# A change to a kernel

A Trainium2 kernel in raw Bass. Each change is traced through the code before it is run; then its result is given, and at the end why.

## The inputs

From the reference program:

~~~python
D_MODEL = 1024
BATCH = 1
SEQ = 256
DEPTH = 1
CTX_LEN = 256
GRID_W = 64
EPS = 1e-6
N_MOD = 9
D_FF = 2816
M_HEADS = 4
M_HD = 128
M_W = M_HEADS * M_HD
CONV_W = 3
CHUNK = 128
POOL_WINDOWS = (2, 4, 8, 16)
POOL_GROUPS = len(POOL_WINDOWS)
POOL_W = 512
POOL_GW = POOL_W // POOL_GROUPS
MIX_W = M_W + POOL_W
M_COLS = 3 * M_W + 4 * M_HEADS
IN_COLS = M_COLS + POOL_W
DEPTH_2 = 2
CHUNK_2 = 64
Q_BLOCK = 128
N_BRANCHES = 3
BRANCH_WIDTH = 512
SB_HEADS = 8
SB_HEAD_DIM = BRANCH_WIDTH // SB_HEADS
CONV_CHANNELS = BRANCH_WIDTH
CONV_WIDTH = 31
GLA_HEADS = 4
GLA_KEY_DIM = BRANCH_WIDTH // 2
GLA_VALUE_DIM = BRANCH_WIDTH
GLA_HEAD_K = GLA_KEY_DIM // GLA_HEADS
GLA_HEAD_V = GLA_VALUE_DIM // GLA_HEADS
GLA_GATE_RANK = 16
GLA_GATE_TAU = 16.0
NORM_EPS = 1e-6
IN_WIDTHS = (
    BRANCH_WIDTH, BRANCH_WIDTH, BRANCH_WIDTH,
    2 * CONV_CHANNELS,
    GLA_KEY_DIM, GLA_KEY_DIM, GLA_VALUE_DIM,
    GLA_VALUE_DIM,
    GLA_GATE_RANK,
    N_BRANCHES * D_MODEL,
)
def setup_inputs(seed=0):
    out = dict(first_inputs(seed))
    for name, value in second_inputs(seed + 1).items():
        if name != "x":
            out[name + "_2"] = value
    return out
def setup_inputs(seed=0):
    import zlib
    import numpy as np
    out = dict(_drawn_inputs(seed))
    spreads = {}
    factors = {'conv_b': 3.141,
     'i_bias': 6.059,
     'head_norm': 2.898,
     'conv_ln_b_2': 5.466,
     'gla_b_alpha_2': 8.0}
    for name, (base, spread) in spreads.items():
        noise = np.random.default_rng([zlib.crc32(name.encode()), seed]).standard_normal(out[name].shape)
        drawn = base * np.exp(spread * noise) if base else spread * noise
        out[name] = __import__('jax').numpy.asarray(drawn.astype(out[name].dtype))
    for name, factor in factors.items():
        out[name] = (out[name] * factor).astype(out[name].dtype)
    return out
~~~

## The kernel

This version passes the check below. Parts that the changes do not touch are left out, as marked.

~~~python
from contextlib import ExitStack
import numpy as np
import concourse.bass as bass
from concourse import mybir
F32 = mybir.dt.float32
F32R = mybir.dt.float32r
U16 = mybir.dt.uint16
ALU = mybir.AluOpType
ACT = mybir.ActivationFunctionType
AX = mybir.AxisListType.X
D, T, FF = 1024, 256, 2816
EPS = 1e-6
# ... lines 13 to 26 left out
NCOL = _at
# ... lines 28 to 66 left out
MODS = (0, 2, 1, 3, 6, 7, 8, 9, 4, 5, 12, 13, 10, 11, 14, 15, 16, 17)
# ... lines 68 to 80 left out
class Tables:
    def __init__(self, I):
        self.I = I
        self.units, self.subs, self.spent = [], [], []
        self.bank, self.uses, self.turn = {}, [0] * 8, 0
# ... lines 86 to 89 left out
        self.slot, self.due, self.before, self.holder = [], [], [], [None] * NSPL
# ... lines 91 to 105 left out
    def place(self):
# ... lines 107 to 109 left out
        if s in self.guard:
            kind, key, due, _ = self.guard.pop(s)
# ... lines 112 to 137 left out
        bank = self.dealt.get(key, bank)
        b = self.turn % 8 if bank is None else bank
        self.bank[key] = (b, self.uses[b])
# ... lines 141 to 164 left out
    def rows(self, src, n, chunk=None):
        w = src.shape[1]
        self.unit([(slice(0, n * w), n, src.rearrange("(k p) n -> p k n", p=128))], min(1024, n * w), max(1, n * w // 1024), chunk)
    def cols(self, w, c, width):
# ... lines 169 to 175 left out
    def mod(self, nb, bank=None):
# ... lines 177 to 193 left out
    def settle(self, bank=None):
# ... lines 195 to 241 left out
    def walk(self):
        I = self.I
# ... lines 244 to 340 left out
    def beside(self, g):
# ... lines 342 to 345 left out
        if g == 3:
            self.product(("v", "c"), 2, lambda: self.cols(w, 512, 512))
            self.product(("gin", "c"), 1, lambda: self.cols(w, 1536, 128))
        if g == 4:
            self.product(("u", "c"), 2, lambda: self.cols(w, 0, 512))
# ... lines 351 to 360 left out
    def latent(self):
        w = self.I["w_in"]
        self.product(("v", "x"), 2, lambda: self.cols(w, 512, 512))
        self.product(("og",), 2, lambda: self.cols(w, 1024, 512))
# ... lines 365 to 367 left out
        self.product(("gin", "x"), 1, lambda: self.cols(w, 1536, 128))
        self.product(("u", "x"), 2, lambda: self.cols(w, 0, 512))
        self.take("gi", "x")
        self.take("gf", "x")
        self.product(("pu",), 2, lambda: self.cols(w, 1552, 512))
# ... lines 373 to 395 left out
    def mixer(self, l):
        w = self.I["w_in_2"][l]
        put = lambda name, banks, c, width: self.product((name, l), banks, lambda: self.cols(w, c, width))
# ... lines 399 to 433 left out
        self.take("var", l, bank=turn(5))
# ... lines 435 to 449 left out
class Memory:
    def __init__(self, nc, stack, I, out):
        self.nc, self.I, self.out = nc, I, out
# ... lines 453 to 457 left out
        self.free = [sem(f"bank_free{i}") for i in range(8)]
        self.dve, self.act = sem("dve_step"), sem("act_step")
        self.pair_hi, self.xt_done = sem("pair_hi_done"), sem("xt_half_done")
        self.sil_done, self.sumsq, self.rstd, self.normed, self.x_new = (sem(n) for n in (
            "silu_done", "sumsq_done", "rstd_done", "normed_done", "x_half_new"))
        self.ld_cols, self.ld_ident, self.ld_x, self.ld_ctx, self.ld_sel = (sem(f"ld_{n}") for n in ("cols", "ident", "x", "ctx", "sel"))
# ... lines 464 to 485 left out
        self.eps_set, self.head_sum, self.head_root, self.conv_root = (sem(n) for n in ("eps_set", "head_sum", "head_root", "conv_root"))
# ... lines 487 to 496 left out
    def place(self):
# ... lines 498 to 508 left out
        self.cols, o = self.at(o, "cols", [128, NCOL + 3])
# ... lines 510 to 597 left out
        self.S, o = self.at(o, "S", [128, 8, 2, 129])
# ... lines 599 to 643 left out
    def place_mixer(self, o):
# ... lines 645 to 651 left out
        self.hst2, o = self.at(o, "hst2", [128, 4, 8])
        self.gv, o = self.at(o, "gv", [128, 2, 512])
        self.uC, o = self.at(o, "uC", [128, 4, 286])
# ... lines 655 to 668 left out
class Sync:
    def __init__(self, m, e):
        for u, sources in enumerate(m.t.units):
# ... lines 672 to 690 left out
            for part, n, src in sources:
# ... lines 692 to 695 left out
                e.dma_start(dst, src).then_inc(m.raw_in[u % NRAW], 16)
# ... lines 697 to 705 left out
class Pool:
    def __init__(self, m, e):
        self.m, self.e, self.t = m, e, m.t
        self.nstat, self.nsum, self.nfloor, self.nmean, self.nconv = 8, 16, 0, 0, 0
        I, t = m.I, m.t
        bias = lambda k: I["b_mod"][0:1, MODS[k] * 512:MODS[k] * 512 + 512]
        e.wait_ge(m.dve, 1)
        for k in range(2):
            e.dma_start(m.brow[0:2, k, :], bias(k).partition_broadcast(2)).then_inc(m.ld_bmod[k], 16)
        for k in range(2, 18):
# ... lines 716 to 719 left out
            if k == 12:
                e.dma_start(m.gb[:, :], I["gate_b"]).then_inc(m.ld_gate, 16)
                e.dma_start(m.wk[:, :, :], I["w_k"].rearrange("h d e -> d h e")).then_inc(m.ld_gate, 16)
                e.wait_ge(m.normed, 12)
# ... lines 724 to 743 left out
            if k < EARLY:
                e.dma_start(m.brow[0:2, k % 2, :], bias(k).partition_broadcast(2)).then_inc(m.ld_bmod[k % 2], 16)
            else:
# ... lines 747 to 749 left out
                e.dma_start(m.brow[0:1, k % 2, :], bias(k)).then_inc(m.ld_bmod[k % 2], 16)
# ... lines 751 to 764 left out
        for l in range(2):
            for j in range(3):
# ... lines 767 to 769 left out
                if j != 1:
                    floor = self.spread()
# ... lines 772 to 815 left out
    def rooted(self, o, mean, done):
# ... lines 817 to 819 left out
        e.tensor_tensor(o, mean, m.cols[:, NCOL:NCOL + mean.shape[-1]], ALU.pow).then_inc(done, 1)
# ... lines 821 to 824 left out
    def spread(self):
        m, e = self.m, self.e
        st, fl = self.stat(), self.stat()
        self.squared()
        self.squared()
        e.tensor_scalar(st[:, 2:4], st[:, 0:2], EPS, None, ALU.add).then_inc(m.mean_done, 1)
        self.rooted(st[:, 4:6], st[:, 2:4], m.pool_rstd)
        e.tensor_scalar(fl[:, 0:2], st[:, 0:2], 4 * EPS, 4 * EPS * EPS, ALU.mult, ALU.add).then_inc(m.floor_done, 1)
        self.nfloor += 1
        return fl
    def last(self, keys, res, renorm, late=False, floor=None):
        m, e = self.m, self.e
        st = [self.stat() for _ in range(2)]
# ... lines 838 to 841 left out
        for i in range(2):
# ... lines 843 to 846 left out
            e.tensor_scalar(st[i][:, 4:5], st[i][:, 1:2], st[i][:, 0:1], EPS / res ** 2 if floor is None else floor[:, i:i + 1],
# ... lines 848 to 851 left out
    def both(self, st, res, renorm):
        m = self.m
        for i in range(2):
            self.added(st[i], EPS / res ** 2)
# ... lines 856 to 858 left out
    def normalize(self):
        s = self.stat()
        self.added(s, EPS)
        self.rooted(s[:, 3:4], s[:, 4:5], self.m.pool_rstd)
class Tensor:
# ... lines 864 to 879 left out
    def evacuated(self, *key):
        b, n = self.t.bank[key]
        self.e.wait_ge(self.m.free[b], n + 1)
# ... lines 883 to 955 left out
    def turned(self, key, half, src):
        bank, full = self.bank(*key, half)
        for c in range(4):
            k = 4 * half + c
            ins = self.e.transpose(bank[:, c * 128:c * 128 + 128], src[:, k * 128:k * 128 + 128], self.m.ident[:, :])
        ins.then_inc(full, 1)
    def shape_z(self, key, i):
        m = self.m
        for half in range(2):
            self.nn += 1
            self.e.wait_ge(m.normed, self.nn)
# ... lines 967 to 982 left out
    def own(self, s, i):
        if s in (0, 2) and self.source[i]:
            self.evacuated(*self.source[i], s // 2)
        elif s in (0, 2):
            self.e.wait_ge(self.m.xt_done, self.ready[i] - (s == 0))
# ... lines 988 to 993 left out
        bank, full = self.bank("mod", nb)
# ... lines 995 to 1028 left out
        bank, full = self.bank("mod2", nb, 0)
# ... lines 1030 to 1035 left out
    def ffn(self, f, xT, shape, ahead, lead, tail, spots):
        m, e = self.m, self.e
        hTh, hTl = m.ffn[min(f, 2)][:2]
        self.product([("up", f, 0), ("up", f, 1)], xT, 2, 4, 2, 512, self.own, lead=lead, hooks={(0, spots[0]): lambda: shape(1)})
# ... lines 1040 to 1071 left out
    def first_block(self):
# ... lines 1073 to 1077 left out
        for half in range(2):
            for i in range(2):
                e.wait_ge(m.normed, 2 * i + half + 1)
# ... lines 1081 to 1098 left out
        self.own(2, 0)
        self.own(2, 1)
# ... lines 1101 to 1121 left out
        bank, full = self.bank("kt", i)
# ... lines 1123 to 1134 left out
    def beside(self, g):
# ... lines 1136 to 1140 left out
        if g == 3:
            self.product([("v", "c")], cT, 2, 4, 2, 512, lambda s, i: self.own(s, 2 + i))
# ... lines 1143 to 1161 left out
    def latent(self):
        m, e = self.m, self.e
        xT = (m.xTh, m.xTl)
        self.product([("v", "x"), ("og",)], xT, 2, 4, 2, 512, self.own, lead=6, hooks={(0, 5): lambda: self.shape_z(("sh1", 1), 1)})
# ... lines 1166 to 1189 left out
        bank, full = self.bank("TO", "x")
# ... lines 1191 to 1201 left out
        bank, full = self.bank("AO")
# ... lines 1203 to 1229 left out
        bank, full = self.bank("AV", k)
# ... lines 1231 to 1249 left out
    def mixer(self, l):
        m, e = self.m, self.e
        xT = (m.xTh, m.xTl)
        self.product([("gate0", l), ("gate5", l)], xT, 2, 4, 2, 512, self.own, lead=8,
# ... lines 1254 to 1265 left out
        bank, full = self.bank("la", l)
# ... lines 1267 to 1271 left out
        def values(p):
            b, _ = self.t.bank["bo", l, p // 2]
# ... lines 1274 to 1293 left out
        def scores(p):
# ... lines 1295 to 1298 left out
            for i, n in ((0, 256), (1, 128)):
                for x, (bank, _) in enumerate(pair):
# ... lines 1301 to 1366 left out
        self.product([("gate4", l)], xT, 2, 4, 2, 512, self.idle, between={0: lambda: averaged(1, "var")})
# ... lines 1368 to 1401 left out
class Scalar:
    def __init__(self, m, e):
# ... lines 1404 to 1407 left out
        e.dma_start(m.cols[:, 0:NCOL], m.I["cols"]).then_inc(m.ld_cols, 16)
# ... lines 1409 to 1416 left out
    def own(self):
        self.na += 1
        self.e.wait_ge(self.m.act, self.na)
    def fill(self):
# ... lines 1421 to 1441 left out
        elif q in t.paired:
            for k in range(8):
                a = t.gains[q][0] + k
                ins = e.activation(wh[:, k, :], raw[:, k, :], ACT.Copy, scale=m.cols[:, a:a + 1])
            ins.then_inc(m.whi_done, 1)
        else:
            a, n = t.gains[q]
            for k in range(n):
                c = slice(k * width // n, (k + 1) * width // n)
                ins = e.activation(wh[:, c], raw[:, c], ACT.Copy, scale=m.cols[:, a + k:a + k + 1])
# ... lines 1452 to 1460 left out
    def stream(self, nsub, lead=0, spot=1, before=None, then=None, between={}, each=None):
        if lead:
            ahead = self.used + self.pending
            self.force(ahead + min(lead, spot + 2))
            before()
            self.force(ahead + lead)
            if then:
                then()
            for _ in range(self.pending + lead):
                self.use()
            self.pending = 0
        for u in range(lead, nsub):
            self.force(self.used + 1)
            self.use()
            if u in between:
                between[u]()
            if each:
                each()
    def filled(self, *key):
        b, n = self.t.bank[key]
        self.e.wait_ge(self.m.full[b], n + 1)
        return self.m.psum[b], self.m.free[b]
    def evacuated(self, *key):
        b, n = self.t.bank[key]
        self.e.wait_ge(self.m.free[b], n + 1)
# ... lines 1486 to 1488 left out
    def hi(self, dst, src):
        self.n.pair += 1
        self.e.activation(dst, src, ACT.Copy).then_inc(self.m.pair_hi, 1)
    def square(self, ss, src, scale=1.0):
# ... lines 1493 to 1495 left out
        self.e.activation(self.m.junk[:, 0:src.shape[-1]], src, ACT.Square, scale=scale, accum_out=ss).then_inc(self.m.sumsq, 1)
    def shift(self, key, half, j, s, xTh, i):
        m, e = self.m, self.e
        sc, sh, k = m.gcol[:, j, s, :], m.modc[:, j, 0, s, :], 4 * half
        bank, free = self.filled(*key, half)
# ... lines 1501 to 1503 left out
        for c in range(4):
            ins = e.activation(full[:, c, :], bank[:, c * 128:c * 128 + 128], ACT.Identity,
                               scale=sc[:, k + c:k + c + 1], bias=sh[:, k + c:k + c + 1])
# ... lines 1507 to 1519 left out
    def gained(self, key, i):
        for half in range(2):
            bank, _ = self.filled(*key, half)
            self.hi(self.m.xTh[:, 4 * half:4 * half + 4, i * 128:i * 128 + 128], bank[:, :].rearrange("p (c n) -> p c n", c=4))
    def normalize(self, x, z, ready=None, loaded=None):
# ... lines 1525 to 1534 left out
        for half in range(2):
            c = slice(half * 512, half * 512 + 512)
            e.activation(z[:, c], x[:, c], ACT.Copy, scale=st[:, 3:4]).then_inc(m.normed, 1)
    def renormalize(self, x, z, ready, between):
# ... lines 1539 to 1546 left out
        for half in range(2):
            c = slice(half * 512, half * 512 + 512)
            e.activation(z[:, c], x[:, c], ACT.Copy, scale=st[:, 3:4]).then_inc(m.normed, 1)
# ... lines 1550 to 1563 left out
    def words(self, f, g):
        m, e = self.m, self.e
        hTh, _, words, _, _, turned = m.hidden(f)[:6]
# ... lines 1567 to 1573 left out
    def gate(self, f, g, sil, rs=None):
        m, e = self.m, self.e
        for i in range(2):
            bank, _ = self.filled("up", f, g, i)
            if g >= 2:
                self.evacuated("up", f, g - 2, i)
            e.activation(sil[:, 2 * (g % 2) + i, :], bank[:, 0:256], ACT.Silu, scale=1.0 if rs is None else rs[:, i:i + 1]).then_inc(m.sil_done, 1)
    def ffn(self, f, scaled, renorm, ahead, lead, tail, spot, fills):
# ... lines 1582 to 1589 left out
        def scales():
            nonlocal rs
            st, _ = self.stat(), self.stat()
# ... lines 1593 to 1597 left out
        self.stream(8, lead=lead, spot=spot, before=before, then=scales if scaled else None)
# ... lines 1599 to 1611 left out
    def last(self, nsub, keys, res, renorm, ahead, tail, fills, late=False, between={}):
        m, e = self.m, self.e
        pre, weighed, new, norm, shaped, new1, norm1 = FILLS[fills]
        st = [self.stat() for _ in range(2)]
        def weigh(half, i):
            bank, _ = self.filled(*keys[half][i])
# ... lines 1618 to 1652 left out
        bank, free = self.filled("up", f, g, 0)
# ... lines 1654 to 1658 left out
    def hide_rows(self, f, g):
        m, e = self.m, self.e
        hg = m.first[3]
        for i in range(2):
            bank, _ = self.filled("up", f, g, i)
# ... lines 1664 to 1676 left out
    def first_block(self):
# ... lines 1678 to 1680 left out
        e.activation(m.sct[:, :, 0:2], m.cols[:, CV["c"]:CV["c"] + 16].rearrange("p (k s) -> p k s", s=2), ACT.Silu).then_inc(m.c_silu, 1)
        e.wait_ge(m.ld_ctx, 16)
        st = [self.stat() for _ in range(2)]
# ... lines 1684 to 1686 left out
        for i in range(2):
            self.n.rstd += 1
            e.wait_ge(m.rstd, self.n.rstd)
            for half in range(2):
                c = slice(half * 512, half * 512 + 512)
                e.activation(m.zc[:, i, c], m.xc[:, i, c], ACT.Copy, scale=st[i][:, 3:4]).then_inc(m.normed, 1)
# ... lines 1693 to 1698 left out
        self.stream(8, between={5: lambda: self.hide("c", 0)})
# ... lines 1700 to 1708 left out
        st = [self.stat() for _ in range(2)]
        for u in range(2 * NG):
            self.force(self.used + 1)
            if u == NG - 1:
                for i in range(2):
                    bank, _ = self.filled("dn", "c", 0, 0, i)
# ... lines 1715 to 1718 left out
        def post(i):
            bank, _ = self.filled("dn", "c", 0, 1, i)
# ... lines 1721 to 1736 left out
    def log_gates(self, part, R):
# ... lines 1738 to 1742 left out
        self.own()
        e.activation(t1, t1, ACT.Exp, scale=-1.0).then_inc(m.act, 1)
        self.own()
        e.activation(t1, t1, ACT.Ln, bias=1.0).then_inc(m.lf_log, 1)
    def context_gates(self):
        m, e = self.m, self.e
        e.wait_ge(m.po_dve, 1)
        for c in range(2):
            cs = slice(c * 128, c * 128 + 128)
            ins = e.activation(m.Rc[:, 1, cs], m.Rc[:, 5, cs], ACT.Exp, bias=m.mst[:, 5 + c:6 + c])
# ... lines 1753 to 1758 left out
    def keys(self, tiles, kt):
        for n, i in enumerate(tiles):
            bank, free = self.filled("kt", i)
            self.e.activation(kt[:, n, :], bank[:, :], ACT.Copy, scale=float(128) ** -0.5).then_inc(free, 1)
# ... lines 1763 to 1778 left out
    def latent(self):
        m, e = self.m, self.e
        self.stream(8, lead=6, spot=5, before=lambda: self.shape(("sh1", 1), 1, 0, m.xTh))
# ... lines 1782 to 1788 left out
        self.stream(4, between={0: lambda: self.log_gates("x", m.Rx), 1: self.latent_conv, 3: self.decays})
# ... lines 1790 to 1793 left out
        for h in range(4):
            bank, _ = self.filled("qk", h)
# ... lines 1796 to 1807 left out
        for k in range(8):
            row = k // 4 * 32 + k % 4
            bank, _ = self.filled("E", k)
            if k >= 4:
                self.filled("AV", k - 4)
            for i in range(2):
                ins = e.activation(m.E[:, k % 4, i * 128:i * 128 + 128], bank[:, i * 128:i * 128 + 128], ACT.Exp, bias=m.Cx[:, i, row:row + 1])
# ... lines 1815 to 1827 left out
        for h in range(2):
            bank, _ = self.filled("ho", "ml", h)
            self.hi(m.xTh[:, 2 * h:2 * h + 2, :].rearrange("p c n -> p (c n)"), bank[:, :])
        self.force(self.used + 6)
    def attended(self, k):
        m, e = self.m, self.e
        bank, free = self.filled("AV", k)
        e.wait_ge(m.den_done, k + 1)
        for i in range(2):
            ins = e.activation(m.fullb[:, i, k * 128:k * 128 + 128], bank[:, i * 256:i * 256 + 128], ACT.Copy, scale=m.den[:, k, 2 + i:3 + i])
        ins.then_inc(free, 1)
    def decays(self):
# ... lines 1840 to 1844 left out
        e.activation(m.PO[:, 3, :], m.PO[:, 3, :], ACT.Exp, scale=-1.0)
        for c in range(2):
            cs = slice(c * 128, c * 128 + 128)
            e.activation(m.PO[:, 1, cs], cm[:, cs], ACT.Exp, scale=-1.0, bias=m.mst[:, 2 + c:3 + c])
            ins = e.activation(m.PO[:, 5, cs], w[:, cs], ACT.Exp, bias=m.mst[:, 7 + c:8 + c])
# ... lines 1850 to 1855 left out
    def mixer(self, l):
# ... lines 1857 to 1859 left out
        def evac(o, func, *key, scale=1.0, cols=slice(0, 512)):
            bank, free = self.filled(*key)
            e.activation(o, bank[:, cols], func, scale=scale).then_inc(free, 1)
        self.stream(8, lead=8, spot=7, before=before)
# ... lines 1864 to 1869 left out
            evac(m.sg[:, 2 * i:2 * i + 2, :].rearrange("p c n -> p (c n)"), ACT.Sigmoid, "cg", l, i)
        self.stream(4)
        for name, o, scale in (("sq", m.qT, 64.0 ** -0.5), ("sk", m.kT, 1.0)):
            self.stream(4)
            for i in range(2):
                evac(o[:, 2 * i:2 * i + 2, :].rearrange("p c n -> p (c n)"), ACT.Copy, name, l, i, scale=scale)
        self.stream(4)
        for i in range(2):
            evac(m.sv[:, i, :], ACT.Copy, "sv", l, i)
        self.stream(1)
        self.stream(2)
        evac(m.gq[:, :, :].rearrange("p c n -> p (c n)"), ACT.Copy, "gq", l, 0, scale=64.0 ** -0.5)
        self.stream(4)
        for i in range(2):
            e.wait_ge(m.gv_done, 2 * l + i + 1)
            evac(m.gr[:, i, 0:256], ACT.Silu, "gvr", l, i, cols=slice(256, 512))
        self.stream(2)
        for i in range(2):
            evac(m.gr[:, i, 256:512], ACT.Silu, "gr", l, i, cols=slice(0, 256))
        e.preload_act_table_set("natural_log_exp_and_others")
        l1 = m.l1[:, :, :].rearrange("p t n -> p (t n)")
        bank, _ = self.filled("la", l)
        e.activation(l1, bank[:, :], ACT.Abs).then_inc(m.act, 1)
        self.own()
        e.activation(l1, l1, ACT.Exp, scale=-1.0).then_inc(m.act, 1)
        self.own()
        e.activation(l1, l1, ACT.Ln, bias=1.0).then_inc(m.la_ln, 1)
        step = [0]
        def values(h):
            if h % 4 == 3:
                bank, _ = self.filled("bo", l, h // 4)
                hp = h // 2
                self.hi(m.bT[0][0][:, hp - 1:hp + 1, :].rearrange("p c n -> p (c n)"), bank[:, :])
        def sticks(h):
            e.wait_ge(m.stick_mm, 8 * l + h + 1)
            b, n = self.t.bank["sc", l, h]
            e.activation(m.ex[:, h % 3, :], m.psum[b][:, 0:384], ACT.Exp).then_inc(m.free[b], 1)
        def scores(h):
            bank, _ = self.filled("sc", l, h)
            x = m.ex[:, h % 3, :]
            if h in (5, 6):
                self.filled("bo", l, 0)
            elif h >= 3:
                e.wait_ge(m.value_mm, 2 * l + 1 + (h == 7))
            e.activation(x, bank[:, 0:384], ACT.Abs).then_inc(m.act, 1)
            self.own()
            e.activation(x, x, ACT.Exp, scale=-1.0).then_inc(m.act, 1)
            self.own()
            e.activation(x, x, ACT.Ln, bias=1.0).then_inc(m.ln_done, 1)
        def each():
            n = step[0]
            step[0] += 1
            if 2 <= n < 10:
                values(n - 2)
            if 1 <= n < 9:
                sticks(n - 1)
            if n < 8:
                scores(n)
        def keys():
            for i in range(2):
                bank, _ = self.filled("gk", l, i)
                e.activation(m.gk[:, i, :], bank[:, 0:256], ACT.Copy).then_inc(m.gk_done, 1)
        def opens(c):
            for i in range(2):
                evac(m.gate[:, c, i, :], ACT.Copy, f"gate{c}", l, i)
        self.stream(4, between={3: keys}, each=each)
        bank, free = self.filled("ch", l)
        e.activation(m.lam[:, :], bank[:, 0:8], ACT.Exp).then_inc(free, 1)
        e.wait_ge(m.la_done, l + 1)
        evac(l1, ACT.Exp, "gt", l)
        self.stream(4, between={3: lambda: opens(1)}, each=each)
        H, M = (m.z[:, i, :].rearrange("p (t n) -> p t n", t=2) for i in range(2))
        def reads():
            for i in range(2):
                for x in range(2):
                    bank, free = self.filled("go", l, i, x)
                    o = H[:, i, :].rearrange("p (a b n) -> p a b n", a=2, b=2)[:, :, x, :]
                    e.activation(o, bank[:, 0:256].rearrange("p (a n) -> p a n", a=2), ACT.Copy).then_inc(free, 1)
            self.evacuated("go", l, 1, 1)
            e.activation(M, H, ACT.Square).then_inc(m.hsq_done, 1)
# ... lines 1950 to 1962 stand in the diff
        root(m.hst2[:, 2, :], m.hst2[:, 1, :], m.hst2[:, 0, :], 1.0 / 128, m.head_root)
        def squares():
            self.evacuated("mu", l)
            e.activation(m.sg[:, :, :], y, ACT.Square).then_inc(m.cvs_done, 1)
        def heads():
            for h in range(2):
                bank, _ = self.filled("ho", l, h)
                self.hi(m.bT[2][0][:, 2 * h:2 * h + 2, :].rearrange("p c n -> p (c n)"), bank[:, :])
        self.stream(4, between={1: squares, 2: heads})
        opens(3)
        def opened(c):
            if c in (3, 4):
                self.evacuated(f"gate{c}", l, 1)
# ... lines 1976 to 1983 stand in the diff
        for c in OPENED[4:]:
            opened(c)
        self.force(self.used + 4)
        for c in range(4):
            a = CV["lng"] + 4 * l + c
            b = CV["lnb"] + 4 * l + c
            e.wait_ge(m.cvn_done, 4 * l + c + 1)
            e.activation(y[:, c, :], y[:, c, :], ACT.Silu, scale=m.cols[:, a:a + 1], bias=m.cols[:, b:b + 1]).then_inc(m.act, 1)
            self.own()
            self.hi(m.bT[1][0][:, c, :], y[:, c, :])
            if c == 1:
                self.force(self.used + 5)
        def merge(half):
            if half:
                self.force(self.used + 4)
            for i in range(2):
                bank, _ = self.filled("mg", l, i, half)
                self.hi(m.xTh[:, 4 * half:4 * half + 4, i * 128:i * 128 + 128], bank[:, :].rearrange("p (c n) -> p c n", c=4))
            self.limit = len(self.t.subs)
        for g in (0, 2, 1):
            for half in range(2):
                self.stream(2, between={1: lambda: merge(0)} if g == 1 and half else {})
        self.limit = self.t.first["wo2", l, 0] + 5
        self.last(4, [[("wo2", l, half, i) for i in range(2)] for half in range(2)], 1.0, False, lambda: self.gained(("sh", 3 + 2 * l, 0), 0), TAIL, "wo2", late=True,
                  between={0: lambda: merge(1)})
class Vector:
    def __init__(self, m, e):
        self.m, self.e, self.t, self.n = m, e, m.t, Halves()
        self.limit = len(m.t.subs)
        self.lq = self.used = self.nv = self.nmod = self.nopen = self.pending = self.nscale = self.npool = 0
        self.first_block()
        for l in range(2):
            gp = [m.gp[:, 0, :]] * 2
            self.ffn(2 + 2 * l, True, gp, True, lambda: self.gained(("shm", l, 0), 0), LEAD, TAIL, 5, "mixer", loaded=16 * (3 * l + 1))
            self.mixer(l, gp)
            self.ffn(3 + 2 * l, True, gp, False, (lambda: self.gained(("sh", 4, 0), 0)) if l == 0 else None, LEAD, TAIL, 5, "ffn",
                     loaded=16 * (3 * l + 3))
    def step(self):
        self.nv += 1
        return self.nv
    def own(self):
        self.e.wait_ge(self.m.dve, self.step())
    def fill(self):
        m, e, t = self.m, self.e, self.t
        q = self.lq
        u, j, width = t.subs[q]
        e.wait_ge(m.whi_done, q + 1)
        wh, wl, raw = m.wh[t.slot[q]][:, 0:width], m.wl[t.slot[q]][:, 0:width], m.raw[:, u % NRAW, j * width:(j + 1) * width]
        if q in t.paired:
            wh, raw = (v.rearrange("p (k n) -> p k n", k=8) for v in (wh, raw))
            wh, wl, raw = wh[:, :, 0:64], wh[:, :, 64:128], raw[:, :, 0:64]
        if t.gains[q] is None:
            e.tensor_tensor(wl, raw, wh.bitcast(F32), ALU.subtract).then_inc(m.wlo_done, 1)
        elif q in t.paired:
            for k in range(8):
                a = t.gains[q][0] + k
                ins = e.scalar_tensor_tensor(out=wl[:, k, :], in0=raw[:, k, :], scalar=m.cols[:, a:a + 1], in1=wh[:, k, :].bitcast(F32),
                                             op0=ALU.mult, op1=ALU.subtract)
            ins.then_inc(m.wlo_done, 1)
        else:
            a, n = t.gains[q]
            for k in range(n):
                c = slice(k * width // n, (k + 1) * width // n)
                ins = e.scalar_tensor_tensor(out=wl[:, c], in0=raw[:, c], scalar=m.cols[:, a + k:a + k + 1], in1=wh[:, c].bitcast(F32),
                                             op0=ALU.mult, op1=ALU.subtract)
            ins.then_inc(m.wlo_done, 1)
        if q in t.part:
            n, kh, k = t.part[q]
            self.mod_part(n, kh, k)
            self.mod_part(n, kh, k + 1)
        self.lq += 1
    def force(self, n):
        while self.lq < n:
            self.fill()
    def use(self):
        self.used += 1
        while self.lq < self.limit and self.t.due[self.lq] <= self.used:
            self.fill()
    def stream(self, nsub, lead=0, spot=1, before=None, then=None, between={}, each=None):
        if lead:
            ahead = self.used + self.pending
            self.force(ahead + min(lead, spot + 2))
            before()
            self.force(ahead + lead)
            if then:
                then()
            for _ in range(self.pending + lead):
                self.use()
            self.pending = 0
        for u in range(lead, nsub):
            self.force(self.used + 1)
            self.use()
            if u in between:
                between[u]()
            if each:
                each()
    def filled(self, *key):
        b, n = self.t.bank[key]
        self.e.wait_ge(self.m.full[b], n + 1)
        return self.m.psum[b], self.m.free[b]
    def evacuated(self, *key):
        b, n = self.t.bank[key]
        self.e.wait_ge(self.m.free[b], n + 1)
    def held(self, *key):
        b, _ = self.t.bank[key]
# ... lines 2089 to 2095 left out
    def lo(self, dst, src, hi):
        self.n.pair += 1
        self.e.wait_ge(self.m.pair_hi, self.n.pair)
        return self.e.tensor_tensor(dst, src, hi.bitcast(F32), ALU.subtract)
    def rsqrt(self, y, h, u, done, pause=None):
# ... lines 2101 to 2103 left out
        self.own()
        e.tensor_scalar(y.bitcast(I32), y.bitcast(I32), -1.0, float(0x5f3759df - 2 ** 22 - 2 ** 31), ALU.mult, ALU.add).then_inc(m.dve, 1)
        for n in range(3):
            self.own()
            if y.shape[-1] == 1:
                e.scalar_tensor_tensor(out=u, in0=y, scalar=h, in1=y, op0=ALU.mult, op1=ALU.mult).then_inc(m.dve, 1)
            else:
                e.tensor_tensor(u, y, y, ALU.mult).then_inc(m.dve, 1)
                self.own()
                e.tensor_tensor(u, u, h, ALU.mult).then_inc(m.dve, 1)
            self.own()
            ins = e.scalar_tensor_tensor(out=y, in0=u, scalar=-1.5, in1=y, op0=ALU.add, op1=ALU.mult)
            ins.then_inc(m.dve if n < 2 or done is None else done, 1)
            if n == 0 and pause:
                pause()
        if done is None:
            self.own()
    def normalize(self):
# ... lines 2122 to 2124 left out
        e.tensor_scalar(st[:, 0:1], st[:, 0:1], D * EPS, None, ALU.add).then_inc(m.dve, 1)
# ... lines 2126 to 2129 left out
        self.own()
# ... lines 2131 to 2134 left out
        bank, free = self.filled(*key, half)
# ... lines 2136 to 2166 left out
        bank, free = self.filled("mod", nb)
# ... lines 2168 to 2170 left out
    def mod_part(self, n, kh, k):
# ... lines 2172 to 2182 left out
        src = m.brow[:, n % 2, :] if kh == k == 0 else row
        ins = e.scalar_tensor_tensor(out=row, in0=m.raw[:, u % NRAW, k * 512:k * 512 + 512], scalar=m.sct[:, 4 * kh + k, 0:1], in1=src,
# ... lines 2185 to 2190 left out
    def summed(self, n):
# ... lines 2192 to 2199 left out
        bank, free = self.filled("mod2", nb, 0)
        if kind == 0:
            ins = e.tensor_copy(m.modc[:, j, 0, 0, cs], bank[:, 0:4])
        elif kind == 1:
            a = CV["np1"] + 8 * j + half * 4
            ins = e.scalar_tensor_tensor(out=m.gcol[:, j, 0, cs], in0=bank[:, 0:4], scalar=1.0, in1=m.cols[:, a:a + 4], op0=ALU.add, op1=ALU.mult)
# ... lines 2206 to 2209 left out
    def settle(self):
# ... lines 2211 to 2216 left out
        if kind < 2:
            bank, free = self.filled("mod2", nb, 0)
            cs = slice(half * 4, half * 4 + 4)
            for s in range(2):
                src = bank[:, s:8:2]
                if kind == 0:
                    ins = e.tensor_copy(m.modc[:, j, 0, s, cs], src)
                else:
                    a = CV["np1"] + 8 * j + half * 4
                    ins = e.scalar_tensor_tensor(out=m.gcol[:, j, s, cs], in0=src, scalar=1.0, in1=m.cols[:, a:a + 4], op0=ALU.add, op1=ALU.mult)
# ... lines 2227 to 2234 left out
    def words(self, f, g):
        m, e = self.m, self.e
        hTh, hTl, words, _, _, turned = m.hidden(f)[:6]
# ... lines 2238 to 2254 left out
    def ffn(self, f, scaled, gp, renorm, ahead, lead, tail, spot, fills, loaded=None):
        m, e = self.m, self.e
        _, _, _, htok, _, _, sil = m.ffn[min(f, 2)]
# ... lines 2258 to 2262 left out
        self.stream(8, lead=lead, spot=spot, before=before)
# ... lines 2264 to 2278 left out
    def post(self, x, z, st, res, floor):
# ... lines 2280 to 2282 left out
        self.own()
# ... lines 2284 to 2287 left out
    def last(self, nsub, keys, gp, renorm, ahead, tail, fills, late=False, loaded=None, between={}):
        m, e = self.m, self.e
        pre, weighed, new, norm, shaped, new1, norm1 = FILLS[fills]
        st = [self.stat() for _ in range(2)]
# ... lines 2292 to 2344 left out
        bank, free = self.filled("up", f, g, 1)
# ... lines 2346 to 2361 left out
    def first_block(self):
# ... lines 2363 to 2365 left out
        e.memset(m.cols[:, NCOL:NCOL + 2], -0.5).then_inc(m.dve, 1)
        e.memset(m.cols[:, NCOL + 2:NCOL + 3], EPS).then_inc(m.eps_set, 1)
        for _ in range(3):
# ... lines 2369 to 2384 left out
        self.stream(8, between={5: lambda: self.hide("c", 0)})
# ... lines 2386 to 2397 left out
        st, floor = [self.stat() for _ in range(2)], [0, 0]
        def weigh(half, i):
# ... lines 2400 to 2403 left out
            if half == 0:
                e.tensor_scalar(st[i][:, 0:1], st[i][:, 0:1], D * EPS, None, ALU.add).then_inc(m.dve, 1)
# ... lines 2406 to 2439 left out
    def biased(self, part, R):
# ... lines 2441 to 2444 left out
        for n, name, col in ((0, "gf", 1), (3, "gi", 0)):
            src, free = self.filled(name, part)
            e.tensor_scalar(R[fw, n, :], src[fw, 0:256], m.gb[fw, col:col + 1], None, ALU.add)
            e.tensor_scalar(R[bw, n, :], src[bw, 0:256][:, ::-1], m.gb[bw, col:col + 1], None, ALU.add).then_inc(free, 1)
    def logged(self, part, R, count):
# ... lines 2450 to 2452 left out
        self.own()
    def run(self, part, R, c0, done=None):
# ... lines 2455 to 2463 left out
        self.own()
        for c in range(2):
# ... lines 2466 to 2468 left out
            self.own()
            e.tensor_scalar(m.mst[:, 5 + k:6 + k], cm[:, e0:e1], -1.0, None, ALU.mult).then_inc(m.dve, 1)
            self.step()
            e.tensor_tensor(m.mst[:, k + 1:k + 2], b[:, e0:e1], cm[:, e0:e1], ALU.add).then_inc(done if done and c else m.dve, 1)
            if not (done and c):
                self.own()
    def conv1(self, uP, u):
# ... lines 2476 to 2478 left out
        for h in range(4):
            uh = u[:, h, :]
            c0, c1, c2 = (m.cols[:, CV["cw1"] + 4 * j + h:CV["cw1"] + 4 * j + h + 1] for j in range(3))
            cb = m.cols[:, CV["cb1"] + h:CV["cb1"] + h + 1]
            e.tensor_scalar(uh, uP[:, h, 1:257], c1, cb, ALU.mult, ALU.add).then_inc(m.dve, 1)
            self.own()
            e.scalar_tensor_tensor(out=uh, in0=uP[:, h, 0:256], scalar=c0, in1=uh, op0=ALU.mult, op1=ALU.add).then_inc(m.dve, 1)
            self.own()
# ... lines 2487 to 2495 left out
        bank, free = self.filled("gin", name, 0)
        self.e.tensor_copy(g16[:, :], bank[:, 0:256]).then_inc(free, 1)
    def beside(self, g):
# ... lines 2499 to 2503 left out
        if g == 3:
# ... lines 2505 to 2511 left out
            for _ in range(3):
# ... lines 2513 to 2541 left out
    def latent(self):
        m, e = self.m, self.e
        self.stream(8, lead=6, spot=5, before=lambda: self.shape(("sh1", 1), 1, 0, (m.xTh, m.xTl)))
# ... lines 2545 to 2551 left out
        self.stream(4, between={2: lambda: self.biased("x", m.Rx)})
        self.stream(4, between={0: lambda: self.conv1(m.uPx, m.u), 1: self.latent_gates, 3: self.latent_out})
# ... lines 2554 to 2567 left out
        bank, free = self.filled("TO", "x")
# ... lines 2569 to 2585 left out
        bank, free = self.filled("AO")
# ... lines 2587 to 2603 left out
        def pooled(n):
            bank, free = self.filled("pool", n)
            for g in range(2):
                s = CV["ps"] + 2 * n + g
                ins = e.tensor_scalar(m.yT[:, n, g * 256:g * 256 + 256], bank[:, g * 256:g * 256 + 256], m.cols[:, s:s + 1], None, ALU.mult)
# ... lines 2609 to 2648 left out
    def attended(self, k):
        m, e = self.m, self.e
        d, h, dn = k // 4, k % 4, m.den[:, k, :]
        bank, free = self.filled("AV", k)
        sums = bank[:, 128:512:256]
        e.scalar_tensor_tensor(out=dn[:, 0:2], in0=sums, scalar=-1.0, in1=m.Cx[:, 2:4, d * 32 + h], op0=ALU.mult, op1=ALU.max).then_inc(m.dve, 1)
        self.own()
        e.tensor_tensor(dn[:, 0:2], sums, dn[:, 0:2], ALU.max).then_inc(m.dve, 1)
        self.own()
# ... lines 2658 to 2661 left out
        self.own()
        self.evacuated("AV", k - 4)
        for i in range(2):
            hh, src = m.fullb[:, i, h * 128:h * 128 + 128], bank[:, i * 256:i * 256 + 128]
            ins = e.scalar_tensor_tensor(out=hh, in0=src, scalar=dn[:, 2 + i:3 + i], in1=hh, op0=ALU.mult, op1=ALU.add)
        ins.then_inc(free, 1)
    def head_rms(self, M, st, count):
        m, e = self.m, self.e
        e.wait_ge(m.hsq_done, count)
        if M is not None:
            e.tensor_reduce(st[:, 0, :].rearrange("p (t h) -> p t h", h=4), M.rearrange("p t (h n) -> p t h n", h=4), AX, ALU.add).then_inc(m.dve, 1)
            self.own()
        e.tensor_scalar(st[:, 1, :], st[:, 0, :], 0.5 / 128, 0.5 * EPS, ALU.mult, ALU.add).then_inc(m.dve, 1)
        self.own()
# ... lines 2676 to 2689 left out
    def mixer(self, l, gp):
# ... lines 2691 to 2694 left out
        def tap():
# ... lines 2696 to 2698 left out
            for c in range(4):
                a = CV["cw2"] + 124 * l + 4 * j + c
                b = CV["cb2"] + 4 * l + c
                w_ = m.cols[:, a:a + 1]
                if j == 0:
                    e.tensor_scalar(y[:, c, :], m.uC[:, c, 0:256], w_, m.cols[:, b:b + 1], ALU.mult, ALU.add).then_inc(m.dve, 1)
                    prior[c] = self.step()
                else:
                    e.wait_ge(m.dve, prior[c])
                    ins = e.scalar_tensor_tensor(out=y[:, c, :], in0=m.uC[:, c, j:j + 256], scalar=w_, in1=y[:, c, :], op0=ALU.mult, op1=ALU.add)
# ... lines 2709 to 2713 left out
        self.stream(8, lead=8, spot=7, before=lambda: self.gained(("shm", l, 1), 1))
        self.filled("gate5", l, 1)
        e.memset(m.uC[:, :, 0:30], 0.0)
        self.stream(4)
        self.stream(4)
        for i in range(2):
            self.evacuated("cg", l, i)
            bank, free = self.filled("ca", l, i)
            e.tensor_tensor(m.uC[:, 2 * i:2 * i + 2, 30:286], m.sg[:, 2 * i:2 * i + 2, :],
                            bank[:, :].rearrange("p (c n) -> p c n", c=2), ALU.mult).then_inc(free, 1)
        self.evacuated("ca", l, 1)
        def several(n):
            for _ in range(n):
                tap()
        self.stream(4, each=tap)
        self.stream(4, each=lambda: several(2))
        several(1)
        self.stream(4, each=tap)
        self.stream(1)
        bank, free = self.filled("lr", l, 0)
        e.tensor_copy(m.lr[0:96, :], bank[0:96, 0:256]).then_inc(free, 1)
        self.stream(2)
        self.stream(4)
        for i in range(2):
            bank, _ = self.filled("gvr", l, i)
            e.tensor_copy(m.gv[:, i, 256:512], bank[:, 0:256]).then_inc(m.gv_done, 1)
        self.stream(2)
        step = [0]
        def values(h):
            if h % 4 == 3:
                bank, free = self.held("bo", l, h // 4)
                hp = h // 2
                o = [t[:, hp - 1:hp + 1, :].rearrange("p c n -> p (c n)") for t in m.bT[0]]
                self.lo(o[1], bank[:, :], o[0]).then_inc(free, 1)
        def scores(h):
            bank, free = self.held("sc", l, h)
            e.wait_ge(m.ln_done, 8 * l + h + 1)
            if h >= 2:
                e.wait_ge(m.stick_mm, 8 * l + h - 1)
            e.scalar_tensor_tensor(out=m.spl[:, h % 2, :], in0=bank[:, 0:384], scalar=0.0, in1=m.ex[:, h % 3, :],
                                   op0=ALU.max, op1=ALU.add).then_inc(m.spl_done, 1)
        def each():
            n = step[0]
            step[0] += 1
            several((0, 2, 2, 2, 2, 2, 0, 0, 2, 2, 0, 0)[n])
            if 2 <= n < 10:
                values(n - 2)
            if n < 8:
                scores(n)
        bank, free = self.held("la", l)
        lav = m.la[:, :, :].rearrange("p t n -> p (t n)")
        e.wait_ge(m.la_ln, l + 1)
        e.scalar_tensor_tensor(out=lav, in0=bank[:, :], scalar=0.0, in1=m.l1[:, :, :].rearrange("p t n -> p (t n)"),
                               op0=ALU.min, op1=ALU.subtract).then_inc(free, 1)
        self.evacuated("la", l)
        e.tensor_scalar(lav, lav, 1.0 / 16, None, ALU.mult).then_inc(m.la_done, 1)
        def keys():
            for i in range(2):
                bank, free = self.held("gk", l, i)
                e.wait_ge(m.gk_done, 2 * l + i + 1)
                e.tensor_copy(m.gv[:, i, 0:256], bank[:, 256:512]).then_inc(free, 1)
        self.stream(4, between={3: keys}, each=each)
        self.evacuated("gt", l)
        e.tensor_tensor(m.gk[:, :, :], m.gk[:, :, :], m.l1[:, :, :], ALU.mult).then_inc(m.kd_done, 1)
        self.evacuated("gr", l, 1)
        for i in range(2):
            e.tensor_tensor(m.gr[:, i, :], m.gr[:, i, :], m.gn[:, :], ALU.mult).then_inc(m.dve, 1)
            self.step()
        def chunk(c):
            if c == 0:
                self.evacuated("ch", l)
            bank, free = self.filled("gs", l, c % 2)
            if c == 3:
                self.evacuated("gs", l, 0)
            elif c:
                e.wait_ge(m.state_done, 2 * l + c)
            for p in range(2):
                for x in range(2):
                    r = slice(64 * x, 64 * x + 64)
                    o, src = m.Sg[r, p, c, :], bank[r, c // 2 * 256 + p * 128:c // 2 * 256 + p * 128 + 128]
                    if c == 0:
                        ins = e.tensor_copy(o, src)
                    else:
                        ins = e.scalar_tensor_tensor(out=o, in0=m.Sg[r, p, c - 1, :], scalar=m.lam[r, p * 4 + c:p * 4 + c + 1], in1=src,
                                                     op0=ALU.mult, op1=ALU.add)
            ins.then_inc(free if c >= 2 else m.state_done, 1)
        def chunks(*cs):
            for c in cs:
                chunk(c)
        H, M = (m.z[:, i, :].rearrange("p (t n) -> p t n", t=2) for i in range(2))
        self.stream(4, between={2: lambda: chunks(0, 1), 3: lambda: chunks(2, 3)}, each=each)
# ... lines 2805 to 2814 stand in the diff
            for c in range(4):
                ins = e.tensor_tensor(y[:, c, :], y[:, c, :], bank[:, 0:256], ALU.subtract)
            ins.then_inc(free, 1)
# ... lines 2818 to 2828 stand in the diff
            for i in range(2):
                bank, free = self.held("mg", l, i, half)
                d = slice(4 * half, 4 * half + 4), slice(i * 128, i * 128 + 128)
                self.lo(m.xTl[:, d[0], d[1]], bank[:, :].rearrange("p (c n) -> p c n", c=4), m.xTh[:, d[0], d[1]]).then_inc(free, 1)
            self.limit = len(self.t.subs)
        for g in (0, 2, 1):
            if g == 2:
                for c in range(4):
                    self.lo(m.bT[1][1][:, c, :], y[:, c, :], m.bT[1][0][:, c, :]).then_inc(m.bt_done, 1)
            for half in range(2):
                self.stream(2, between={1: lambda: merge(0)} if g == 1 and half else {})
                for i in range(2):
                    c = 2 * g + half
                    o, gg = m.mg[:, i, half * 512:half * 512 + 512], m.gate[:, c, i, :]
                    bank, free = self.filled("br", l, g, half, i)
                    e.wait_ge(m.open_done, 12 * l + 2 * OPENED.index(c) + i + 1)
                    if g == 0:
                        e.tensor_tensor(o, gg, bank[:, :], ALU.mult).then_inc(free, 1)
                    else:
                        e.tensor_tensor(m.tm[:, i, :], gg, bank[:, :], ALU.mult).then_inc(m.dve, 1)
                        self.own()
                        e.tensor_tensor(o, o, m.tm[:, i, :], ALU.add).then_inc(free, 1)
        self.limit = self.t.first["wo2", l, 0] + 5
        self.last(4, [[("wo2", l, half, i) for i in range(2)] for half in range(2)], gp, False,
                  lambda: self.gained(("sh", 3 + 2 * l, 0), 0), TAIL, "wo2", late=True, loaded=16 * (3 * l + 2),
                  between={0: lambda: merge(1)})
def build(nc, ins, out):
    with ExitStack() as stack:
        m = Memory(nc, stack, ins, out)
        block = stack.enter_context(nc.Block())
        @block.sync
        def _(e):
            Sync(m, e)
        @block.gpsimd
        def _(e):
            Pool(m, e)
        @block.scalar
        def _(e):
            Scalar(m, e)
        @block.vector
        def _(e):
            Vector(m, e)
        @block.tensor
        def _(e):
            Tensor(m, e)
def layout(inputs):
    g = {k: np.ascontiguousarray(v) for k, v in inputs.items()}
    a = {"x": g["x"][0], "ctx": g["ctx"][0], "w_mod": g["w_mod"][0], "b_mod": g["b_mod"], "ffn_w_in": g["ffn_w_in"][0],
         "ffn_w_out": g["ffn_w_out"][0], "w_in": g["w_in"][0], "w_out": g["w_out"][0], "w_q": g["w_q"][0], "w_k": g["w_k"][0],
         "pool_w": g["pool_w"][0], "norm_post": g["norm_post"][0], "norm_post_2": g["norm_post_2"], "head_norm": g["head_norm"],
         "gla_norm_g_2": g["gla_norm_g_2"], "gla_w_alpha_2": g["gla_w_alpha_2"], "gla_b_alpha_2": g["gla_b_alpha_2"]}
    for k in ("ffn1_w_gate_2", "ffn1_w_up_2", "ffn1_w_down_2", "ffn2_w_gate_2", "ffn2_w_up_2", "ffn2_w_down_2", "w_in_2", "w_branch_2", "w_out_2"):
        a[k] = g[k]
    col = lambda v: v.reshape(-1, 128).T
    cc = np.stack([g["c"].reshape(8, 128), g["c_ctx"].reshape(8, 128)], 1).reshape(16, 128).T
    a["cols"] = np.concatenate([cc, col(g["norm_pre"]), col(g["norm_pre_2"]), col(g["conv_w"]), col(g["conv_b"]), col(g["pool_scale"]),
                                col(g["conv_w_2"]), col(g["conv_b_2"]), col(g["conv_ln_g_2"]), col(g["conv_ln_b_2"])], 1)
    gb = np.zeros((64, 2), g["i_bias"].dtype)
    for n, k in enumerate(("i_bias", "f_bias")):
        for d in range(2):
            gb[32 * d:32 * d + 4, n] = g[k][0, d]
    a["gate_b"] = gb
    a.update(constants())
    return {k: np.ascontiguousarray(v) for k, v in a.items()}
def kernel(**inputs):
    import concourse.bacc as _bacc
    from concourse.bass_utils import run_bass_kernel_spmd as _run
    nc = _bacc.Bacc("TRN2", target_bir_lowering=False, num_devices=1)
    arrays, ins = {}, {}
    for name, a in layout(inputs).items():
        arrays[f"in_{name}"] = a
        ins[name] = nc.dram_tensor(f"in_{name}", a.shape, mybir.dt.from_np(a.dtype), kind="ExternalInput").ap()
    out = nc.dram_tensor("out_0", (T, D), F32, kind="ExternalOutput").ap()
    build(nc, ins, out)
    r = _run(nc, [arrays], core_ids=[0])
    return r.results[0]["out_0"].reshape(1, T, D)
~~~

## The check

Each version is built for the chip and then run in the instruction-level simulator with its race detector on. The run must end, and the outputs must be finite and agree with the reference within bounds. A version can fail by a data race, a semaphore race, a deadlock, NaN or inf, wrong values, a read of memory that it has not written, or a refusal by the build. The simulator fills memory that was never written with NaN and refuses most reads of bytes that still belong to an earlier tile.

## Change 1, to the kernel above

~~~diff
--- before.py
+++ after.py
@@ -1950,13 +1950,9 @@
         self.stream(4, between={1: reads}, each=each)
         opens(2)
         y = m.junk[:, :].rearrange("p (c n) -> p c n", c=4)
-        def root(o, log, src, scale, done, free=None):
-            ins = e.activation(log, src, ACT.Ln, scale=scale, bias=m.cols[:, NCOL + 2:NCOL + 3])
-            ins.then_inc(*((free, 1) if free else (m.act, 1)))
-            if free:
-                self.evacuated("var", l)
-            else:
-                self.own()
+        def root(o, log, src, scale, done):
+            e.activation(log, src, ACT.Ln, scale=scale, bias=m.cols[:, NCOL + 2:NCOL + 3]).then_inc(m.act, 1)
+            self.own()
             e.activation(o, log, ACT.Exp, scale=-0.5).then_inc(done, 1)
         e.wait_ge(m.eps_set, 1)
         e.wait_ge(m.head_sum, l + 1)
@@ -1976,8 +1972,8 @@
             for i in range(2):
                 e.activation(m.gate[:, c, i, :], m.gate[:, c, i, :], ACT.Sigmoid).then_inc(m.open_done, 1)
         def first():
-            bank, free = self.filled("var", l)
-            root(m.uC[:, 1, 0:256], m.uC[:, 0, 0:256], bank[:, 0:256], 1.0, m.conv_root, free)
+            bank, _ = self.filled("var", l)
+            root(m.uC[:, 1, 0:256], m.uC[:, 0, 0:256], bank[:, 0:256], 1.0, m.conv_root)
             opened(OPENED[0])
         self.stream(4, between={0: first, **{n: lambda n=n: opened(OPENED[n]) for n in range(1, 4)}})
         opens(4)
@@ -2805,10 +2801,23 @@
         def head_sums():
             e.wait_ge(m.hsq_done, 2 + l)
             e.tensor_reduce(m.hst2[:, 0, :].rearrange("p (t h) -> p t h", h=4), M.rearrange("p t (h n) -> p t h n", h=4), AX, ALU.add).then_inc(m.head_sum, 1)
+            e.wait_ge(m.head_sum, l + 1)
         self.stream(4, between={3: head_sums}, each=each)
         while taps:
             tap()
+        def refine(y, u, h, done=None):
+            e.tensor_tensor(u, y, y, ALU.mult).then_inc(m.dve, 1)
+            self.own()
+            e.tensor_tensor(u, u, h, ALU.mult).then_inc(m.dve, 1)
+            self.own()
+            e.scalar_tensor_tensor(out=y, in0=u, scalar=1.5, in1=y, op0=ALU.add, op1=ALU.mult).then_inc(done or m.dve, 1)
+            if not done:
+                self.own()
+        h = m.hst2[:, 3, :]
+        e.tensor_scalar(h, m.hst2[:, 0, :], -0.5 / 128, -0.5 * EPS, ALU.mult, ALU.add).then_inc(m.dve, 1)
+        self.own()
         e.wait_ge(m.head_root, l + 1)
+        refine(m.hst2[:, 2, :], m.hst2[:, 1, :], h)
         self.head_gate(M, H, m.gr, m.hst2)
         def centred():
             bank, free = self.filled("mu", l)
@@ -2818,11 +2827,16 @@
         self.stream(4, between={0: centred})
         self.head_split(l, m.bT[2])
         n4 = m.uC[:, :, 0:256]
+        def spread():
+            bank, free = self.filled("var", l)
+            e.tensor_scalar(n4[:, 2, :], bank[:, 0:256], -0.5, -0.5 * EPS, ALU.mult, ALU.add).then_inc(m.dve, 1)
+            self.own()
+            e.wait_ge(m.conv_root, l + 1)
+            refine(n4[:, 1, :], n4[:, 3, :], n4[:, 2, :], free)
         def normed():
-            e.wait_ge(m.conv_root, l + 1)
             for c in range(4):
                 e.tensor_tensor(y[:, c, :], y[:, c, :], n4[:, 1, :], ALU.mult).then_inc(m.cvn_done, 1)
-        self.stream(4, between={1: normed})
+        self.stream(4, between={0: spread, 1: normed})
         def merge(half):
             if half:
                 self.force(self.used + 4)
~~~

### Trace

Step 1, the hunks in order.
- Scalar `root`: loses its `free` argument. Its `Ln` always increments `act` and is followed by `self.own()`.
- Scalar `first`: still reads the `var` bank through `root` and writes `uC` rows 0 and 1, but no longer increments `free` of that bank.
- Vector `head_sums`: adds a wait on `head_sum`. New helper `refine`. New column `h = m.hst2[:, 3, :]`. A Newton step on `hst2[:, 2, :]` with `hst2[:, 1, :]` as scratch.
- Vector `spread`, at position 0 of the last `stream(4)`: reads the `var` bank, writes `uC` rows 2, 3 and 1, and increments `free` on the last instruction.
- Vector `normed`: loses its wait on `conv_root`.

Step 2, semaphore counts. Before, `first` gave one increment of `free` for `("var", l)`, from the `Ln`. After, `refine(..., free)` gives one, from the final `scalar_tensor_tensor`, so the bank total is unchanged. On the Scalar queue, `root` now adds one `act` increment in `first`, and `own()` adds one to `na`. For the head root the count is as before. `head_sum` rises once per layer at the printed increment, so `wait_ge(m.head_sum, l + 1)` reads 1 for l=0 and 2 for l=1. `Scalar` waits on the same values. No mismatch appears.

Step 3, `dve` steps. The `h` instruction increments `dve` and `own()` takes one step. The head `refine` has `done=None`: three increments, three `own()` calls. `spread` has one increment and one `own()`, then `refine` with `done=free` has two increments on `dve` and two `own()` calls, while the third instruction increments `free` and takes no step. The count `nv` stays exact.

Step 4, head part. Is `hst2[:, 0, :]` complete when `h` reads it? `e.wait_ge(m.head_sum, l + 1)` inside `head_sums` closes that. Could the scratch write to `hst2[:, 1, :]` overtake the Scalar reader of the log? The Scalar `Exp` reads the log and increments `head_root` on completion, and the refine follows `wait_ge(m.head_root, l + 1)`. Row 3 exists in `[128, 4, 8]`, and it is written before it is read. The refine ends in `own()`, so `head_gate` gets a finished row 2. The body of `head_gate` is left out.

Step 5, arithmetic. With s the sum of squares, h = -0.5·s/128 - 0.5·EPS, and y·(1.5 + h·y²) is the Newton step for 1/sqrt(s/128 + EPS). The conv form uses -0.5·var - 0.5·EPS, again consistent with `scale=1.0` and the `EPS` bias. Values are sound if the data is ordered.

Step 6, the `var` bank has two readers now. Scalar does `bank, _ = self.filled("var", l)` and then `Ln` over `bank[:, 0:256]`. Vector does `bank, free = self.filled("var", l)` and then `e.tensor_scalar(n4[:, 2, :], bank[:, 0:256], ...)`. Both waits are on the same `full[b]` reaching n+1. Is one read held until the other has ended? The Vector wait on `conv_root` stands after its bank read:
 `e.tensor_scalar(n4[:, 2, :], bank[:, 0:256], ...)`, `self.own()`, `e.wait_ge(m.conv_root, l + 1)`.
On the Scalar side nothing waits for Vector. For l=0 both engines are released by the same TensorE increment and can read one bank in all four quadrants together. The Trainium skill's PSUM page says that two different engines on the same bank and quadrant at once raise a collision, with ScalarE reading against VectorE reading included, and that colliding reads return wrong data. Other printed places with both readers order them, for example: `scores` waits for `ln_done`, `la` for `la_ln`, `keys` for `gk_done`, and `lo` for `pair_hi`. This place has no such wait. The suspicion stands for both layers.

Step 7, the read after `refine` in the conv part. The last write of `n4[:, 1, :]` is `scalar_tensor_tensor(out=y, ...).then_inc(done or m.dve, 1)` with `done=free`, and `if not done: self.own()` is skipped. The next reader is `normed`: `e.tensor_tensor(y[:, c, :], y[:, c, :], n4[:, 1, :], ALU.mult)`. The removed wait was on `conv_root`; `spread` keeps one, but it covers only Scalar's first version of the row. What lies between? After `between[0]`, trip u=1 runs `self.force(self.used + 1)` and `self.use()`, perhaps some `fill()` calls. Those wait for `whi_done`, a Scalar increment, and no printed line there waits for `free[b]` of the var bank. A `mod_part` may or may not fall there; its body is partly left out. The VectorE page says that a same-engine read after write is not made safe by the DRAIN and that the back end wants a semaphore. If no fill falls between, the multiply for c=0 directly follows the write. A second unordered pair is therefore present: a write and a read of `uC` row 1.

Step 8, other overlaps in `uC`. Row 0 is the Scalar log, row 1 the root, rows 2 and 3 Vector only. Vector writes row 1 only after `conv_root`, which the Scalar `Exp` increments, so Scalar's write is finished. Is row 2 still being read by a tap? All taps are issued on Vector before this point through `while taps: tap()`, and several `own()` waits and the `centred` bank work follow. The tap tail is left out, but no printed line puts a new reader on row 2.

Step 9, can the moved wait lock up? `spread` at u=0 waits for `var` filled and for `conv_root`. Tensor issues `averaged(1, "var")` in `between={0: ...}` of `gate4`, after sub-tile 0. Vector has filled sub-tile 0 before `spread`. Scalar calls `first` at the same position 0, before any later fill, and its `Ln` and `Exp` need only `full[b]`, `act` and their own order. `free[b]` comes from Vector with no later fill needed. No cycle is formed by the printed lines.

Step 10, operand legality. The new `tensor_scalar` has one PSUM input and an fp32 SBUF output. `refine` works only in SBUF with equal shapes, [128, 8] and [128, 256]. Nothing there invites a refusal.

Step 11, weighing. Two faults of one kind remain. The first met is the `var` bank read by ScalarE and VectorE behind the same `full` wait, with no edge between them. The second is `normed` reading row 1 with no wait for the refining write. Both depend on missing edges rather than values, so a race detector is expected to report an unordered access or bank conflict in layer 0. The forecast is a data race.

Verdict before the run: it fails with a data race (chance of passing: 5 in 100).

### Result

The version failed with a data race.

~~~text
PsumBankConflict: PSUM bank conflict (core 0): DVE READ(bank2) and the earlier Activation READ(bank2) both use PSUM bank 2, partitions 0-31, and nothing orders them: the earlier instruction is Activation instruction #933 and engine DVE is only synchronized with Activation instructions through #932.
Prior Instruction I-3657 : ACT Activation wait:S[bank_full2]>=35 out=[dt.float32@uC_204_set:[[1144, 128], [1, 256]]] in=[dt.float32@bank2_set:[[512, 128], [1, 256]], dt.float32@cols_62_set+382:[[383, 128], [1, 1]], 1, 0] func=ActivationFunctionType.Ln  update:S[act_step]++1
Current Instruction I-7817 : DVE TensorScalarPtr wait:S[bank_full2]>=35 out=[dt.float32@uC_204_set+572:[[1144, 128], [1, 256]]] in=[dt.float32@bank2_set:[[512, 128], [1, 256]], -0.5, -0.0000005] op0=AluOpType.mult reverse0=False op1=AluOpType.add reverse1=False apply_transpose=False is_tensor_scalar_addr=False is_scalar_tensor_tensor=False is_tensor_tensor_scan=False negate_second_output=False  update:S[dve_step]++1
  Fi
~~~

## Trying a fix

Step 6 found this: I-3657 is the `Ln` in `first`, Activation #933, I-7817 is the `tensor_scalar` in `spread`, and DVE knows Activation only through #932. The `conv_root` wait must precede that read. Step 7's gap before `normed` needs the final increment of `free` waited for.

~~~diff
--- before.py
+++ after.py
@@ -2830,9 +2830,10 @@
         def spread():
             bank, free = self.filled("var", l)
+            e.wait_ge(m.conv_root, l + 1)
             e.tensor_scalar(n4[:, 2, :], bank[:, 0:256], -0.5, -0.5 * EPS, ALU.mult, ALU.add).then_inc(m.dve, 1)
             self.own()
-            e.wait_ge(m.conv_root, l + 1)
             refine(n4[:, 1, :], n4[:, 3, :], n4[:, 2, :], free)
         def normed():
+            self.evacuated("var", l)
             for c in range(4):
                 e.tensor_tensor(y[:, c, :], y[:, c, :], n4[:, 1, :], ALU.mult).then_inc(m.cvn_done, 1)
~~~

The `Exp` that raises `conv_root` waits for the `Ln`, so Vector reads the bank only after Scalar has finished. `evacuated("var", l)` orders row 1 before the multiplies. Both waits concern work already issued, no count changes, and a later increment of `free` follows reuse of the bank. A pass is likely; the remaining risk is a left-out reader of `act`, `uC` or `hst2`, or a slot dependency behind the later release. Chance of passing: 88 in 100.

The patched version passed the check.

The run confirms that both reported reads are now ordered. The added `evacuated` wait was not tested alone, and the patched version was not run on a chip. This is a cure that keeps the whole change. Vector's bank read now waits for Scalar's `Exp` too, though the `Ln` alone would do. "Both waits concern work already issued" holds only for `evacuated`; the `Exp` is on Scalar's queue and may still be to come.

## Why change 1 failed

The deciding rule is in the message and in the Trainium skill's PSUM page: two engines may not use one bank and quadrant at once, reads against reads included. Before the change only Scalar read this bank here, and Vector waited for `conv_root` in `normed`.

For row 1 the rule is that a same-engine read after a write on VectorE needs a semaphore wait or an explicit drain. A chip is exposed to the bank fault; whether the bank reads overlap there was not run. It is exposed to the row 1 fault if no other Vector instruction falls between the write and the first multiply. The printed code does not settle that.

The trace in hindsight. The forecast was right, and step 6 decided it. Steps 2, 3, 5, 9 and 10 hold for the parts of the change that the patched version keeps.

Step 7's second fault was not reached by the failing run. The patched version closes it with `self.evacuated("var", l)`. Whether it would have been reported was not run, and step 7 leaned on partly left-out fill code. Steps 4 and 8 left `head_gate` and the tap tail unseen. The pass shows no fault there in the simulator.

To carry over. When a change gives a PSUM bank a second reading engine, check that, where both touch the same quadrant, one of the two reads waits for the completion of the other, since the shared `full` wait orders neither reader against the other. When a final increment is redirected to a bank's `free`, check that a wait for that write's completion still stands before each read of the result, on the same engine too.
